# A change to a kernel

A Trainium2 kernel in raw Bass. Each change is traced through the code before it is run; then its result is given, and at the end why.

## The inputs

From the reference program:

~~~python
D_MODEL = 1024
BATCH = 1
SEQ = 512
DEPTH = 2
GRID_W = 64
CTX_LEN = 256
D_MIX = D_MODEL
BRANCH_W = D_MIX // 2
A_HEADS = 8
A_QK = BRANCH_W // (2 * A_HEADS)
A_V = 2 * A_QK
CONV_W = 3
C_HEADS = 8
C_HEAD_DIM = BRANCH_W // C_HEADS
NA_KH = 8
NA_KW = 16
D_GROUPS = 8
D_GROUP_W = BRANCH_W // D_GROUPS
Q_BLOCK = 128
ROPE_BASE = 10000.0
EPS = 1e-6
N_EVEN = (DEPTH + 1) // 2
N_ODD = DEPTH // 2
EVEN_IN = 8 * BRANCH_W
ODD_IN = 6 * BRANCH_W
N_MIXERS = 2
N_ATTN_LAYERS = (DEPTH + 1) // 2
N_SGU_LAYERS = DEPTH // 2
N_HEADS = 16
N_KV_HEADS = 4
HEAD_DIM = 64
Q_PER_KV = N_HEADS // N_KV_HEADS
WINDOW = 128
BLOCK = 128
Q_DIM = N_HEADS * HEAD_DIM
KV_DIM = N_KV_HEADS * HEAD_DIM
QKV_DIM = Q_DIM + 2 * KV_DIM
ALIBI_MAX_BIAS = 8.0
CHUNK = 128
SGU_HALF = 3 * D_MODEL
N_SGU_GROUPS = 8
SGU_GROUP_DIM = SGU_HALF // N_SGU_GROUPS
D_FF = 2816
CONV_WIDTH = 3
_drawn_inputs = setup_inputs
def setup_inputs(seed=0):
    out = dict(first_inputs(seed))
    for name, value in second_inputs(seed + 1).items():
        if name != "x":
            out[name + "_2"] = value
    return out
def setup_inputs(seed=0):
    import zlib
    import numpy as np
    out = dict(_drawn_inputs(seed))
    spreads = {}
    factors = {'lam_a': 8.0,
     'rpb_c': 6.061,
     'sgu_ln_g_2': 4.099,
     'sgu_ln_b_2': 8.0,
     'sgu_b_s_2': 2.931,
     'ffn_conv_b_2': 3.935}
    for name, (base, spread) in spreads.items():
        noise = np.random.default_rng([zlib.crc32(name.encode()), seed]).standard_normal(out[name].shape)
        drawn = base * np.exp(spread * noise) if base else spread * noise
        out[name] = __import__('jax').numpy.asarray(drawn.astype(out[name].dtype))
    for name, factor in factors.items():
        out[name] = (out[name] * factor).astype(out[name].dtype)
    return out
~~~

## The kernel

This version passes the check below. Parts that the changes do not touch are left out, as marked.

~~~python
import math
from contextlib import ExitStack
import numpy as np
import concourse.bass as bass
from concourse import mybir
from concourse.alu_op_type import AluOpType as ALU
ACT = mybir.ActivationFunctionType
AX = mybir.AxisListType.X
F32 = mybir.dt.float32
F32R = mybir.dt.float32r
ds = bass.ds
P = 128
D = 1024
KT = D // P
TX, TC = 512, 256
TA = TX + TC
WORK = 32768
RING = 3
# ... lines 19 to 31 left out
    at = 0
# ... lines 33 to 54 left out
def build_kernel(nc, dram, out):
    with ExitStack() as ctx:
# ... lines 57 to 63 left out
        whi = sb("whi", [P, RING, 2048])
# ... lines 65 to 95 left out
        ps = ctx.enter_context(nc.psum_tensor("ps", [P, 8, 512], F32))
        def place(name, at, shape, dtype=F32):
# ... lines 98 to 136 left out
        h2hi, h2lo = parts("h2hi", 0, [KT, TX]), parts("h2lo", 4096, [KT, TX])
# ... lines 138 to 169 left out
        rx, rc, sums = ps[:, 7, :], ps[:, 6, TC:2 * TC], ps[:, 6, 48:54]
# ... lines 171 to 173 left out
        raw_loaded = [sem(f"raw_loaded{i}") for i in range(RING)]
        split_done = sem("split_done")
        panel_done = sem("panel_done")
# ... lines 177 to 183 left out
        NORMS = ["pre0", "post0", "pre1", "post1", "mixpre0", "mixpost0", "ffnpre0", "ffnpost0",
                 "mixpre1", "mixpost1", "ffnpre1"]
        NORM = {k: i for i, k in enumerate(NORMS)}
        BY_TILE = {"pre1": 0}
        ADDS = KT - 2
        ADDED = {k: 0 if k == "pre1" else KT - 1 if "pre" in k else ADDS for k in NORMS}
        CTX_SQ, CTX_ADD = KT, KT - 1
        ADD_AT = {k: sum(ADDED[j] for j in NORMS[:i]) for i, k in enumerate(NORMS)}
# ... lines 192 to 199 left out
        C_AT = {"post0": 0, "pre1": KT}
        rx_copied = sem("root_copied")
        out_half = sem("out_last_half")
        cast_ahead = sem("second_panel_cast")
        n_full = {k: sem(f"{k}_full") for k in ("pre0", "pre1")}
# ... lines 205 to 211 stand in the diff
        rot_mm, rot_done = sem("rotated"), sem("rope_done")
        mod_in, mod1_in, mod_used, late_in = ([sem(f"mod_in{i}") for i in range(6)], sem("mod1_in"),
                                                sem("mod_used"), sem("late_in"))
        ea = {k: sem(f"even_{k}") for k in ("scores", "negmax", "exp", "probs", "transposed",
                                            "stack", "bank_shared", "copied", "pv", "out", "hi", "lo", "sq", "sums", "var", "root",
                                            "inverse", "spread", "normed", "mixed", "lam", "lam_exp")}
        oa = {k: sem(f"odd_{k}") for k in ("scores", "negmax", "exp", "transposed", "bank_shared",
                                           "copied", "copied_dve", "pv", "out", "hi", "lo", "bias_in", "bias",
                                           "inverse", "spread", "normed", "mixed_hi", "mixed_d", "mixed")}
        o_free = sem("odd_free")
        fo = {k: sem(f"fourier_{k}") for k in ("const", "folded", "half", "copied", "full", "out")}
        y_free = sem("out_panels_free")
        Y_AT = {"out0": 0, "out1": 4, "wo": 8, "ffn0_out": 12, "sgu_out": 20, "ffn1_out": 28}
        v_free = sem("v_copied")
        alibi_ready, dist_in = sem("alibi_ready"), sem("dist_in")
        sa = {k: sem(f"swa_{k}") for k in ("scores", "negmax", "exp", "transposed", "copied", "copied_dve", "pv", "out",
                                           "hi", "lo", "k_hi", "k_lo", "v_prev", "inverse", "spread", "scaled",
# ... lines 229 to 235 stand in the diff
        EVEN_UNITS = [(hp, t, a) for hp in range(4) for t in range(6) for a in range(2)]
        EVEN_MOVES = [2 if t < 4 else 1 for _, t, _ in EVEN_UNITS]
        moved = [sum(EVEN_MOVES[:u]) for u in range(len(EVEN_UNITS) + 1)]
        ROPE = [(side, j) for j in range(4) for side in range(2)]
        EV_BANK, OV_BANK = (0, 1, 4, 2, 3, 5), (0, 1, 2, 3, 4, 5)
        FOUR_BANK = (3, 4, 6, 7)
        WITH_PREV = [sum(1 for v in range(u) if v % 4) for u in range(17)]
# ... lines 243 to 249 left out
        def _(sp):
# ... lines 251 to 255 left out
            def load(phase, k, n):
                if n >= RING:
                    sp.wait_ge(panel_done, n - RING + 1)
                sp.dma_start(raw[:, n % RING, 0:WIDTH_OF[n]], dram[phase][k, :, :])\
                    .then_inc(raw_loaded[n % RING], 16)
# ... lines 261 to 280 left out
            def build_stack(hp):
                sp.wait_ge(ea["lo"], 2 * (hp + 1))
                if hp < 2:
                    sp.wait_ge(panel_done, 15 + hp)
# ... lines 285 to 319 left out
            for t in range(4):
                sp.wait_ge(n_post, FINAL_POST + t + 1)
# ... lines 322 to 324 left out
        def _(pe):
            def r(ap):
                return ap.bitcast(F32R)
            def mm3(o, lhi, llo, rhi, rlo, first, last, **kw):
                pe.matmul(o, r(lhi), r(rhi), start=first, stop=False, **kw)
                pe.matmul(o, r(lhi), r(rlo), start=False, stop=False, **kw)
                return pe.matmul(o, r(llo), r(rhi), start=False, stop=last, **kw)
            def w(n, hl, kt, width=256, at=0, cols=P):
                return (whi, wlo)[hl][:, n % RING, kt * width + at:kt * width + at + cols]
            def x_part(n, bank, j, kt, hi, lo, first, last):
                return mm3(ps[:, bank, :], w(n, 0, kt, at=j * P), w(n, 1, kt, at=j * P),
                           hi[:, kt, 0:TX], lo[:, kt, 0:TX], first, last)
            def ctx_part(n, bank, j, kt, hi, lo, first, last, **kw):
                return mm3(ps[:, bank, j * TC:(j + 1) * TC], w(n, 0, kt, at=j * P), w(n, 1, kt, at=j * P),
                           hi[:, kt, TX:TA], lo[:, kt, TX:TA], first, last, **kw)
            def feature_panel(n, banks, cbank, hi, lo, kts=range(KT), between=None):
                pe.wait_ge(split_done, n + 1)
                for j in range(2):
                    if j and between is not None:
                        between()
                    for i, kt in enumerate(kts):
# ... lines 346 to 348 left out
                last.then_inc(panel_done, 1)
            def paced_panel(n, banks, cbank, hi, lo, parts_made, kts=range(KT)):
                pe.wait_ge(split_done, n + 1)
                for i, kt in enumerate(kts):
                    pe.wait_ge(parts_made, i + 1)
                    x_part(n, banks[0], 0, kt, hi, lo, i == 0, i == KT - 1)
                    if cbank is not None:
                        ctx_part(n, cbank, 0, kt, hi, lo, i == 0, i == KT - 1)
                    last = x_part(n, banks[1], 1, kt, hi, lo, i == 0, i == KT - 1)
                if cbank is not None:
# ... lines 359 to 364 stand in the diff
                    pe.wait_ge(parts_made, kt + 1)
                    for i in range(2):
                        for j in range(2):
                            last = x_part(n + i, 2 * i + j, j, kt, hi, lo, kt == 0, kt == KT - 1)
                        if kt == KT - 1:
                            last.then_inc(panel_done, 1)
# ... lines 371 to 377 left out
            def token_panel(n, bank, tiles, hi, lo):
                pe.wait_ge(split_done, n + 1)
# ... lines 380 to 382 left out
                last.then_inc(panel_done, 1)
# ... lines 384 to 390 left out
            def wide_tile(n, half, bank, t, hi, lo):
                for kt in range(4 * half, 4 * half + 4):
                    last = wide_part(n, bank, t, kt, hi, lo)
                return last
            def wide_second_half(n, banks, hi, lo):
                pe.wait_ge(split_done, n + 1)
# ... lines 397 to 400 left out
                last.then_inc(panel_done, 1)
# ... lines 402 to 424 left out
            def column_sums(tile, tiles, first, last):
                for t in tiles:
                    done = pe.matmul(ps[:, 6, 48 + t:49 + t], tile[:, t * P:(t + 1) * P], ones[:, 0:1],
                                     start=first and t == tiles[0], stop=last, skip_group_check=True)
                return done
            def last_out_panel(n, banks, hi, lo, norm, kts=range(KT)):
                pe.wait_ge(split_done, n + 1)
# ... lines 432 to 438 left out
                last.then_inc(panel_done, 1)
# ... lines 440 to 479 left out
            def first_panel(kts):
                for kt in kts:
                    pe.wait_ge(n_ok["pre0"], kt + 1)
# ... lines 483 to 489 left out
            for g in range(4):
# ... lines 491 to 500 left out
                if g == 0:
                    pe.wait_ge(split_done, 1)
# ... lines 503 to 507 left out
            last.then_inc(panel_done, 1)
            def even_panel(e):
# ... lines 510 to 516 left out
                if e == 4:
                    pe.wait_ge(split_done, e + 1)
# ... lines 519 to 522 left out
                    last.then_inc(panel_done, 1)
# ... lines 524 to 580 left out
            def even_pv(p, half):
                hp, t, _ = EVEN_UNITS[2 * p]
# ... lines 583 to 628 left out
            def head_spread(t):
                pe.wait_ge(ea["inverse"], t + 1)
                if t:
                    pe.wait_ge(ea["normed"], t)
# ... lines 633 to 638 left out
            def out0_pair(i):
                kt = kts0[i]
                if i == 0:
                    pe.wait_ge(split_done, p0 + 2)
                    pe.wait_ge(ea["exp"], 96)
                pe.wait_ge(ea["mixed"], i + 1)
                for k in range(2):
                    for j in range(2):
                        x_part(p0 + k, 2 * k + j, j, kt, h1hi, h1lo, i == 0, i == KT - 1)
                        last = ctx_part(p0 + k, 4 + k, j, kt, h1hi, h1lo, i == 0 and j == 0, i == KT - 1,
                                        skip_group_check=True)
                    if i == KT - 1:
                        last.then_inc(panel_done, 1)
# ... lines 652 to 675 left out
            pe.wait_ge(n_sq, KT * NORM["post0"] + 2)
# ... lines 677 to 679 left out
            pe.wait_ge(n_sq, KT * NORM["post0"] + 4)
            pe.wait_ge(c_sq, CTX_SQ + 4)
            pe.wait_ge(split_done, p0 + 4)
# ... lines 683 to 692 left out
            last.then_inc(panel_done, 1)
# ... lines 694 to 713 left out
            pe.wait_ge(split_done, p0 + 9)
# ... lines 715 to 718 left out
            last.then_inc(panel_done, 1)
# ... lines 720 to 723 left out
            for t in range(2):
                for f in range(4):
# ... lines 726 to 730 left out
                    if f % 2:
                        last.then_inc(fo["half"], 1)
# ... lines 733 to 736 left out
            last.then_inc(fo["half"], 1)
# ... lines 738 to 831 left out
            pe.wait_ge(split_done, p0 + 2)
            pe.wait_ge(oa["exp"], 32)
            pe.wait_ge(oa["copied_dve"], 16)
            for i, kt in enumerate(kts1):
                if i == 2:
                    pe.wait_ge(oa["normed"], 1)
                    odd_spread(3)
                pe.wait_ge(oa["mixed_d"] if i < 4 else oa["mixed"], i % 4 + 1)
                for k in range(2):
                    for j in range(2):
                        last = x_part(p0 + k, 3 + 2 * k + j, j, kt, o1hi, o1lo, i == 0, i == KT - 1)
                    if i == KT - 1:
                        last.then_inc(panel_done, 1)
            pe.wait_ge(oa["normed"], 4)
            feature_panel(p0 + 2, (0, 1), None, o1hi, o1lo, kts1)
            pe.wait_ge(y_free, Y_AT["out1"] + 1)
            pe.wait_ge(n_sq, KT * NORM["post1"] + 2)
            last_out_panel(p0 + 3, (3, 4), o1hi, o1lo, "post1", kts1)
            pe.wait_ge(y_free, Y_AT["out1"] + 2)
# ... lines 851 to 857 stand in the diff
                s = k % 3
                pe.wait_ge(q_scaled, k - 2)
                feature_panel(p0 + k, (2 * s, 2 * s + 1), None, h2hi, h2lo)
            pe.wait_ge(q_scaled, 3)
            token_panel(p0 + 5, 4, 4, h2hi, h2lo)
            def swa_scores(u):
# ... lines 864 to 870 left out
                keys = slice((n - 1) * P + k0, (n - 1) * P + 256)
                for j in range(2):
                    for i in range(3):
                        for half in range(2):
                            rows = slice(64 * half, 64 * half + 64)
                            q = (sqh, sql)[i == 2][rows, 2 * g + j, n * P:(n + 1) * P]
                            k = skl[rows, g, keys] if i == 1 else r(whi[rows, SSTK[0], g * TX + keys.start:g * TX + keys.stop])
                            last = pe.matmul(ps[:, 2 * (u % 2) + half, j * 256 + k0:j * 256 + 256], q, k,
                                             start=i == 0, stop=i == 2)
                last.then_inc(sa["scores"], 1)
            def swa_transposes(u):
                pe.wait_ge(sa["exp"], 4 * (u + 1))
                for kt in range(0 if u % 4 else 1, 2):
                    if kt == 0:
                        pe.wait_ge(sa["copied"], WITH_PREV[u])
                    elif u:
# ... lines 887 to 890 left out
            def swa_pv(u):
# ... lines 892 to 898 left out
                for kt in range(0 if n else 1, 2):
                    for half in range(2):
                        last = pe.matmul(ps[64 * half:64 * half + 64, 6, u % 2 * 256:u % 2 * 256 + 256],
                                         (sv if kt else svp)[:, n - 1 + kt, g * 64:g * 64 + 64],
                                         spt[u % 2][:, kt, half * 256:half * 256 + 256],
                                         start=kt == (0 if n else 1), stop=kt == 1)
                last.then_inc(sa["pv"], 1)
            def swa_spread(u):
                pe.wait_ge(sa["inverse"], u + 1)
                if u:
                    pe.wait_ge(sa["scaled"], u)
                for j in range(2):
                    for half in range(2):
                        at = 32 + 4 * (u % 4) + 2 * half + j
                        to = u % 2 * 256 + j * P
                        last = pe.matmul(ps[64 * half:64 * half + 64, 7, to:to + P],
# ... lines 915 to 925 left out
                    swa_spread(u - 1)
            swa_spread(15)
            swa_pv(15)
            out_projection("wo", "mixpost0", h2hi, h2lo, sa["mixed"])
            last_sums("mixpost0")
# ... lines 931 to 937 stand in the diff
                for n in range(3, 22):
                    b = 2 * (n % 3)
                    pe.wait_ge(ff["scaled"], layer * FT + n - 2)
                    feature_panel(p0 + n, (b, b + 1), None, h2hi, h2lo)
                    if layer == 1 and 6 <= n < 14:
                        x_tokens(n - 6)
                pe.wait_ge(ff["scaled"], layer * FT + FT)
# ... lines 945 to 948 left out
            def x_tokens(g):
# ... lines 950 to 954 left out
                last.then_inc(xt["made"], 1)
            def final_out():
                p0 = FIRST["ffn1_out"]
                for p in range(FT // 2):
                    pe.wait_ge(split_done, p0 + p + 1)
                    pe.wait_ge(ff["gated"], FT + 2 * p + 2)
                    for t in range(4):
                        if (p, t) == (0, 3):
                            pe.wait_ge(xt["copied"], 8)
                        for i in range(2):
                            kt = 2 * p + i
                            for half in range(2):
                                at = i * D + half * 512
                                last = mm3(ps[:, 2 * t + half, :], mhi[:, kt, t * P:(t + 1) * P], mlo[:, kt, t * P:(t + 1) * P],
                                           whi[:, (p0 + p) % RING, at:at + 512], wlo[:, (p0 + p) % RING, at:at + 512],
                                           kt == 0, kt == FT - 1)
                        if p == FT // 2 - 1 or t == 3:
                            last.then_inc(panel_done, 1)
            def long_out(phase, norm, kts, gated, made=0):
                p0 = FIRST[phase]
                for i, (t, half) in enumerate(HALVES):
                    n = p0 + i
                    if half == 0 and t >= 4:
                        pe.wait_ge(y_free, Y_AT[phase] + t - 3)
                        pe.wait_ge(n_sq, KT * NORM[norm] + t - 3)
                    pe.wait_ge(split_done, n + 1)
                    if t < 2:
                        pe.wait_ge(gated, made + kts * (half + 1))
                    if (t, half) == (KT - 1, 1):
                        acc_sums(norm)
                    for kt in range(kts):
                        last = mm3(ps[:, t % 4, :], w(n, 0, kt, width=P), w(n, 1, kt, width=P),
                                   mhi[:, half * kts + kt, :], mlo[:, half * kts + kt, :],
                                   half == 0 and kt == 0, half == 1 and kt == kts - 1)
                    last.then_inc(panel_done, 1)
                last_sums(norm)
                spread(norm, range(4))
            ffn(0)
            p0 = FIRST["sgu_v"]
# ... lines 994 to 1001 stand in the diff
            pre_sums("mixpre1")
            pe.wait_ge(split_done, p0 + 3)
            for t in range(2):
                wide_tile(p0 + 2, 0, 4 + t, t, h2hi, h2lo)
            spread("mixpre1", range(4))
            wide_tile(p0 + 2, 0, 6, 2, h2hi, h2lo)
            pe.wait_ge(rx_copied, 3)
            wide_tile(p0 + 2, 0, 7, 3, h2hi, h2lo).then_inc(panel_done, 1)
            wide_second_half(p0 + 3, range(4, 8), h2hi, h2lo)
            for g in range(2, 6):
                base = 4 * (g % 2)
                pe.wait_ge(split_done, p0 + 2 * g + 1)
                for t in range(4):
                    pe.wait_ge(sg["v"], 4 * (g - 2) + t + 1)
                    last = wide_tile(p0 + 2 * g, 0, base + t, t, h2hi, h2lo)
                last.then_inc(panel_done, 1)
                wide_second_half(p0 + 2 * g + 1, range(base, base + 4), h2hi, h2lo)
# ... lines 1019 to 1024 left out
            for k in range(12):
# ... lines 1026 to 1030 left out
                feature_panel(p0 + k, (2 * s, 2 * s + 1), None, h2hi, h2lo)
                if k == 0:
                    pe.wait_ge(sg["normed"], 4)
# ... lines 1034 to 1045 left out
        def _(act):
            order = [0, 0]
            def step(ins):
                order[1] += 1
                ins.then_inc(act_order, 1)
                act.wait_ge(act_order, order[0] + order[1])
            def tell(ins, done, value):
                ins.then_inc(done, 1)
                act.wait_ge(done, value)
            def copy(o, in_, func=ACT.Identity, **kw):
                return act.activation(o, in_, func, **kw)
            def square(key, kt, src, **kw):
# ... lines 1058 to 1060 left out
                elif kt >= 2:
# ... lines 1062 to 1065 left out
            def ctx_square(i, kt, src):
                if kt >= 2:
                    act.wait_ge(c_acc, CTX_ADD + ADDS * i + max(1, kt - 2))
                elif i:
                    act.wait_ge(c_mm, 1)
                copy(sq[kt % 2][:, TX:TA], src, ACT.Square).then_inc(c_sq, 1)
            def norm_root(key, tiles=range(4)):
                act.wait_ge(n_mm, 2 * NORM[key] + 1)
                tell(copy(root[:, tiles[0]:tiles[-1] + 1], sums[:, tiles[0]:tiles[-1] + 1], ACT.Sqrt, bias=eps[:, 0:1],
                          scale=1.0 / D), n_rt, 2 * NORM[key] + 1)
            def ctx_root(i):
                act.wait_ge(c_mm, 2 * i + 1)
                tell(copy(root[:, 4:6], csums, ACT.Sqrt, bias=eps[:, 0:1], scale=1.0 / D), c_rt, 2 * i + 1)
            def hi_parts(key, hi, layer):
                for kt in range(KT):
                    full = sq[kt % 2]
                    act.wait_ge(n_full[key], kt + 1)
# ... lines 1083 to 1090 stand in the diff
                act.wait_ge(n_mm, 2 * NORM[key] + 2)
                tell(copy(rxs[:], rx), rx_copied, count)
            def mod_row(layer, k):
                n = 12 * layer + k
                act.wait_ge(mod_used, n + 1)
# ... lines 1096 to 1116 left out
            for kt in range(KT):
                full = sq[kt % 2]
                act.wait_ge(n_full["pre0"], 2 * (kt + 1))
                copy(h1hi[:, kt, TX:TA], full[:, TX:TA], bias=modc[0][:, kt, 1:2]).then_inc(n_hi["pre0"], 1)
                copy(h1hi[:, kt, 0:TX], full[:, 0:TX], bias=modc[0][:, kt, 0:1]).then_inc(n_hi["pre0"], 1)
                if kt < 6:
                    mod_row(0, kt + 2)
                elif kt == 6:
                    act.wait_ge(raw_loaded[1], 16)
                    copy(whi[:, 1, :].bitcast(F32R), raw[:, 1, :]).then_inc(cast_ahead, 1)
            def features_out(n, s, o, co, func=ACT.Identity, scale=1.0):
                act.wait_ge(panel_done, n + 1)
                step(copy(co, ps[:, 4 + s, :].rearrange("p (j n) -> p j n", j=2), func, scale=scale))
                return copy(o, ps[:, 2 * s:2 * s + 2, :], func, scale=scale)
            for e in range(8):
# ... lines 1132 to 1135 left out
                if e == 5:
                    for t in range(6):
                        if t < 5:
                            act.wait_ge(wide_done, t + 1)
                        else:
                            act.wait_ge(panel_done, e + 1)
# ... lines 1142 to 1162 left out
            for j in range(4):
                e = 8 + 2 * j
                act.wait_ge(panel_done, e + 1)
# ... lines 1166 to 1172 left out
                act.wait_ge(panel_done, e + 2)
# ... lines 1174 to 1234 left out
            def out_copy(phase, norm, dst, bias=None, banks=(0, 2, 0, 2)):
                act.preload_act_table(ACT.Sqrt)
                for k in range(4):
                    n, b = FIRST[phase] + k, banks[k]
                    for j in range(2):
                        if k == 3 and j == 0:
                            act.wait_ge(out_half, 2 if phase == "out1" else 3)
                        else:
                            act.wait_ge(panel_done, n + 1)
# ... lines 1244 to 1252 left out
            for k in range(4):
                n, s = FIRST["out0"] + k, k % 2
                if k < 3:
                    act.wait_ge(panel_done, n + 1)
# ... lines 1257 to 1260 left out
                if k == 3:
                    copy(y1[:, 6:8, 0:TX], ps[:, 2:4, :]).then_inc(y_free, 1)
                    norm_root("post0")
                    act.wait_ge(panel_done, n + 1)
# ... lines 1265 to 1270 left out
            for kt in range(KT):
                act.wait_ge(n_post, POST["post0"] + kt + 1)
# ... lines 1273 to 1275 left out
            def odd_out(k):
                b, s = k // 2, k % 2
                if b < 4 or b == 5:
                    act.wait_ge(panel_done, FIRST["odd"] + k + 1)
                if b == 4:
                    for t in range(3 * s, 3 * s + 3):
                        if t < 5:
                            act.wait_ge(wide_done, 6 + t)
                        else:
                            act.wait_ge(panel_done, FIRST["odd"] + 10)
# ... lines 1286 to 1298 left out
            for kt in range(KT):
                act.wait_ge(c_ok, C_AT["post0"] + kt + 1)
# ... lines 1301 to 1314 left out
            def odd_hi(hp):
                slot, at = OSTK[hp // 2], hp % 2 * TA
                act.wait_ge(panel_done, FIRST["odd"] + 11 + hp // 2)
                copy(whi[:, slot, at:at + TX].bitcast(F32R), oq[:, hp, :]).then_inc(oa["hi"], 1)
# ... lines 1319 to 1324 left out
            for b in range(4):
                act.wait_ge(fo["half"], b + 1)
# ... lines 1327 to 1330 left out
            act.wait_ge(fo["half"], 5)
            tell(copy(fourx[0:1, :], ps[0:1, 2, :]), fo["copied"], 5)
            p0 = FIRST["odd"]
            act.wait_ge(panel_done, p0 + 12)
# ... lines 1335 to 1372 left out
            for hp in range(4):
                act.wait_ge(oa["normed"], hp + 1)
# ... lines 1375 to 1385 left out
            for g in range(4):
                for half in range(2):
                    step(copy(skd[half * 64:half * 64 + 64, g, :], sk2[g % 2 * 64:g % 2 * 64 + 64, g // 2, :]))
                copy(whi[:, SSTK[0], g * TX:g * TX + TX].bitcast(F32R), skd[:, g, :]).then_inc(sa["k_hi"], 1)
# ... lines 1390 to 1411 left out
            def swa_hi(g):
                act.wait_ge(sa["scaled"], 4 * (g + 1))
                for t in range(2 * g, 2 * g + 2):
                    copy(h2hi[:, t, :], so[:, t, :]).then_inc(sa["mixed_hi"], 1)
# ... lines 1416 to 1428 left out
            def ffn(layer, post):
# ... lines 1430 to 1433 left out
                for n in range(FT):
                    s = n % 2
                    act.wait_ge(ff["scaled"], c0 + n + 1)
# ... lines 1437 to 1450 left out
            def x_tokens(g):
                act.wait_ge(xt["made"], g + 1)
# ... lines 1453 to 1461 left out
            def final_roots():
                act.preload_act_table(ACT.Sqrt)
                for t in range(4):
                    act.wait_ge(panel_done, N_PANELS + t)
# ... lines 1466 to 1470 left out
            def long_copy(phase, norm):
                p0 = FIRST[phase]
                act.preload_act_table(ACT.Sqrt)
                for t in range(KT):
                    act.wait_ge(panel_done, p0 + HALVES.index((t, 1)) + 1)
# ... lines 1476 to 1482 left out
            act.wait_ge(n_rt, 2 * NORM["mixpre1"] + 2)
            for g in range(6):
                for t in range(4):
                    if g and t < 3:
                        act.wait_ge(wide_done, 10 + 3 * (g - 1) + t + 1)
                    else:
                        act.wait_ge(panel_done, FIRST["sgu_v"] + 2 * g + 2)
                    copy(vtok[:, 4 * g:4 * g + 4, t, :],
                         ps[:, 4 * (g % 2) + t, :].rearrange("p (d n) -> p d n", d=4),
                         ACT.Gelu_apprx_tanh, scale=root[:, t:t + 1]).then_inc(sg["v"], 1)
# ... lines 1493 to 1504 left out
        def _(dve):
            order = [0, 0]
            def step(ins):
                order[1] += 1
                ins.then_inc(dve_order, 1)
                dve.wait_ge(dve_order, order[0] + order[1])
            def tell(ins, done, value):
                ins.then_inc(done, 1)
                dve.wait_ge(done, value)
            def split_at(n):
                if n < N_PANELS:
                    slot, width = n % RING, WIDTH_OF[n]
                    dve.wait_ge(raw_loaded[slot], 16 * (n // RING + 1))
# ... lines 1518 to 1520 left out
            def split_piece(n, i):
                slot, at = n % RING, slice(i * 512, i * 512 + 512)
                if i == 0:
                    dve.wait_ge(raw_loaded[slot], 16 * (n // RING + 1))
# ... lines 1525 to 1527 left out
            def add_square(key, kt):
                n = KT * NORM[key]
                dve.wait_ge(n_sq, n + kt + 1)
                a, b = (sq[0], sq[1]) if kt == 1 else (acc, sq[kt % 2])
                tell(dve.tensor_tensor(acc[:, 0:TX], a[:, 0:TX], b[:, 0:TX], ALU.add), n_acc, ADD_AT[key] + kt)
# ... lines 1533 to 1546 left out
            def pre_norm(key, hi, lo, mul, shift):
                dve.wait_ge(n_mm, 2 * NORM[key] + 2)
                def low(kt):
                    full = sq[kt % 2]
                    dve.wait_ge(n_hi[key], kt + 1)
                    dve.scalar_tensor_tensor(out=lo[:, kt, 0:TX], in0=full[:, 0:TX], scalar=shift(kt, 0),
                                             in1=hi[:, kt, 0:TX].bitcast(F32), op0=ALU.add, op1=ALU.subtract)\
                        .then_inc(n_ok[key], 1)
                for kt in range(KT):
                    full = sq[kt % 2]
                    if kt >= 2:
                        dve.wait_ge(n_ok[key], kt - 1)
                    dve.scalar_tensor_tensor(out=full[:, 0:TX], in0=x[:, kt, :], scalar=mul(kt, 0), in1=rx,
                                             op0=ALU.mult, op1=ALU.mult).then_inc(n_full[key], 1)
                    if kt:
                        low(kt - 1)
                low(KT - 1)
                dve.wait_ge(n_ok[key], KT)
            def ctx_pre_norm(hi, lo, mul, shift):
                dve.wait_ge(c_mm, 4)
                def low(kt):
                    dve.wait_ge(c_hi, kt + 1)
                    dve.scalar_tensor_tensor(out=lo[:, kt, TX:TA], in0=sq[kt % 2][:, TX:TA], scalar=shift(kt),
                                             in1=hi[:, kt, TX:TA].bitcast(F32), op0=ALU.add, op1=ALU.subtract)\
                        .then_inc(c_ok, 1)
                for kt in range(KT):
                    if kt >= 2:
                        dve.wait_ge(c_ok, C_AT["pre1"] + kt - 1)
                    dve.scalar_tensor_tensor(out=sq[kt % 2][:, TX:TA], in0=cx[:, kt, :], scalar=mul(kt), in1=rc,
                                             op0=ALU.mult, op1=ALU.mult).then_inc(c_full, 1)
                    if kt:
                        low(kt - 1)
                low(KT - 1)
                dve.wait_ge(c_ok, C_AT["pre1"] + KT)
            def normed(key, y, kt, mul):
                step(dve.scalar_tensor_tensor(out=y[:, kt, 0:TX], in0=y[:, kt, 0:TX], scalar=mul(kt), in1=rx,
# ... lines 1583 to 1604 stand in the diff
            step(dve.tensor_scalar(subl[:], par("subln", 0), 1.0 - LAM0, None, ALU.mult))
            step(dve.tensor_scalar(bq8[:, 0:2], par("b_qkv", 8, 2), -0.125, None, ALU.mult))
            dve.wait_ge(cond_ready, 1)
            for kt in range(1, KT):
                add_square("pre0", kt)
            for kt in range(1, KT):
                dve.wait_ge(c_sq, kt + 1)
                a, b = (sq[0], sq[1]) if kt == 1 else (acc, sq[kt % 2])
                tell(dve.tensor_tensor(acc[:, TX:TA], a[:, TX:TA], b[:, TX:TA], ALU.add), c_acc, kt)
            dve.wait_ge(raw_loaded[0], 16)
            step(dve.tensor_copy(whi[:, 0, :].bitcast(F32R), raw[:, 0, :]))
            norm_inverse("pre0", 6)
            tell(dve.tensor_tensor(wlo[:, 0, :].bitcast(F32R), raw[:, 0, :], whi[:, 0, :], ALU.subtract), split_done, 1)
            def modulation(layer, a, b, count):
                cols = ps[:, 6, 64 * layer:64 * layer + 48].rearrange("p (k c) -> p k c", c=2)
                for c in range(2):
                    tell(dve.tensor_tensor(modc[layer][:, a:b, c], cols[:, a:b, c],
                                           par("b_mod", 24 * layer + a, b - a), ALU.add), mod_ready, count + c)
            def input_scale(layer):
                for c in range(2):
                    step(dve.scalar_tensor_tensor(out=amul[:, :, c], in0=modc[layer][:, 8:16, c], scalar=1.0,
                                                  in1=par("pre", 8 * layer, 8), op0=ALU.add, op1=ALU.mult))
            def output_scale(layer):
                for c in range(2):
                    step(dve.tensor_tensor(gmul[:, :, c], modc[layer][:, 16:24, c], par("post", 8 * layer, 8), ALU.mult))
            def paired(ap, g):
                return ap.rearrange("p (r k) -> p r k", r=2)[:, :, 2 * g:2 * g + 2]
            def modulation_pair(g):
                dve.wait_ge(mod_cols, 2 * g + 2)
                cols = ps[:, 3 if g % 2 == 0 else 6, 0:32].rearrange("p (r k c) -> p r k c", r=2, c=2)
                made = modc[0][:, 0:16, :].rearrange("p (r k) c -> p r k c", r=2)
                tell(dve.tensor_tensor(made[:, :, 2 * g:2 * g + 2, :], cols[:, :, 2 * g:2 * g + 2, :],
# ... lines 1637 to 1641 left out
            def first_low(kt):
                full = sq[kt % 2]
                dve.wait_ge(n_hi["pre0"], 2 * (kt + 1))
# ... lines 1645 to 1733 left out
            for u, (hp, t, a) in enumerate(EVEN_UNITS):
# ... lines 1735 to 1741 left out
                dve.scalar_tensor_tensor(out=p[:, 0, 0:n], in0=p[:, 1, 0:n], scalar=stat[:, 16 + i:17 + i],
                                         in1=p[:, 0, 0:n], op0=ALU.mult, op1=ALU.add).then_inc(ea["probs"], 1)
# ... lines 1744 to 1783 left out
            dve.wait_ge(n_mm, 2 * NORM["post0"] + 2)
# ... lines 1785 to 1799 left out
                tell(dve.tensor_tensor(cx[:, kt, :], cx[:, kt, :], y1c[:, kt, :], ALU.add), c_ok, C_AT["post0"] + kt + 1)
# ... lines 1801 to 1813 left out
            dve.tensor_tensor(fold[:, :, 1:256], oud[:, :, 1:256], mirrored, ALU.add).then_inc(fo["folded"], 1)
            dve.tensor_tensor(fold[:, :, 257:512], oud[:, :, 1:256], mirrored, ALU.subtract).then_inc(fo["folded"], 1)
# ... lines 1816 to 1863 left out
                tell(dve.tensor_tensor(oot[:, hp, :], oot[:, hp, :], ps[:, (0, 1, 2, 0)[hp], :], ALU.mult), oa["normed"], hp + 1)
# ... lines 1865 to 1913 left out
            for k in range(5):
                s = k % 3
                dst = sq8[:, 2 * k:2 * k + 2, :] if k < 4 else sk2[:]
                dve.wait_ge(panel_done, p0 + k + 1)
# ... lines 1918 to 1928 left out
            def swa_max(u):
# ... lines 1930 to 1936 left out
                for q in range(4):
                    dve.tensor_tensor_reduce(out=scr[:, q, k0:256], in0=scr[:, q, k0:256], in1=alibi[:, 4 * g + q, k0:256],
                                             scale=1.0, scalar=nsink[:, q:q + 1], op0=ALU.add, op1=ALU.min,
# ... lines 1940 to 1949 left out
            def swa_scaled(u):
# ... lines 1951 to 1954 left out
                dve.tensor_tensor(o, o, ps[:, 7, u % 2 * 256:u % 2 * 256 + 256].rearrange("p (j n) -> p j n", j=2), ALU.mult)\
                    .then_inc(sa["scaled"], 1)
# ... lines 1957 to 1962 left out
            dve.wait_ge(panel_done, p0 + 6)
# ... lines 1964 to 1983 left out
            def ffn(layer, post, y, copied, mul):
                p0 = FIRST[f"ffn{layer}_in"]
                c0 = layer * FT
                pre = f"ffnpre{layer}"
# ... lines 1988 to 1997 left out
                for n in range(FT):
                    s, b = n % 2, 2 * (n % 3)
                    dve.wait_ge(panel_done, p0 + n + 1)
# ... lines 2001 to 2069 left out
            for k in range(12):
                split_at(p0 + k + 2)
                dve.wait_ge(panel_done, p0 + k + 1)
# ... lines 2073 to 2081 left out
            for t in range(4):
                dve.wait_ge(n_rt, FINAL_ROOT + t + 1)
# ... lines 2084 to 2091 left out
                for i, piece in enumerate(x_tok[0] if t == 0 else [whole[t]]):
                    n = piece.shape[1]
                    ins = dve.tensor_tensor(o[:, at:at + n], o[:, at:at + n], piece, ALU.add)
                    at += n
                    tell(ins, n_post, FINAL_POST + t + 1) if at == D else step(ins)
        @block.gpsimd
        def _(pool):
# ... lines 2099 to 2101 left out
            def lo_part(done, count, hi, full, out):
                pool.tensor_tensor(out.bitcast(F32R), full, hi, ALU.subtract).then_inc(done, 1)
                pool.wait_ge(done, count)
            pool.wait_ge(sg["ws"], 1)
            pool.wait_ge(consts_in, 48)
            def masked_bias(hp):
                pool.wait_ge(oa["bias_in"], 16 * (hp + 1))
                v = bias_t[hp % 2].rearrange("p a r n -> p (a r) n")
                pool.tensor_tensor(v, mask64[:].unsqueeze(1).broadcast_to([P, 30, 64]), v, ALU.subtract)\
                    .then_inc(oa["bias"], 1)
                pool.wait_ge(oa["bias"], hp + 1)
            for hp in range(4):
                masked_bias(hp)
                if hp == 2:
                    pool.wait_ge(fo["out"], 4)
                    for f in range(4):
# ... lines 2118 to 2124 stand in the diff
                pool.tensor_scalar(alibi[:, n, :], small[:, :], slope, None, ALU.mult).then_inc(alibi_ready, 1)
            pool.wait_ge(alibi_ready, N_HEADS)
            pool.wait_ge(v_free, 4)
            pool.tensor_copy(svp[:], sv[:, 0:3, :]).then_inc(sa["v_prev"], 1)
            pool.wait_ge(sa["v_prev"], 1)
            pool.memset(svp[0:1, :, :], 0.0).then_inc(sa["v_prev"], 1)
def _constants():
# ... lines 2132 to 2154 left out
    scale = 1 / math.sqrt(TX * 64)
    cos_t, sin_t = (np.cos(b) * scale).astype(f), (np.sin(b) * scale).astype(f)
# ... lines 2157 to 2245 left out
~~~

## The check

Each version is built for the chip and then run in the instruction-level simulator with its race detector on. The run must end, and the outputs must be finite and agree with the reference within bounds. A version can fail by a data race, a semaphore race, a deadlock, NaN or inf, wrong values, a read of memory that it has not written, or a refusal by the build. The simulator fills memory that was never written with NaN and refuses most reads of bytes that still belong to an earlier tile.

## Change 1, to the kernel above

~~~diff
--- before.py
+++ after.py
@@ -205,7 +205,9 @@
         n_hi = {k: sem(f"{k}_hi") for k in NORMS if "pre" in k}
         n_ok = {k: sem(f"{k}_done") for k in NORMS if "pre" in k}
         n_post = sem("post_norm_done")
-        POST = {k: KT * i for i, k in enumerate(k for k in NORMS if "post" in k)}
+        POSTS = [k for k in NORMS if "post" in k]
+        JOINED = {k: 0 if k in ("post0", "ffnpost1") else 1 for k in POSTS}
+        POST = {k: sum(KT + JOINED[j] for j in POSTS[:i]) for i, k in enumerate(POSTS)}
         e_free, zed, cb_in, sg_in, b_free = (sem(n) for n in ("e_free", "z_made", "cb_copied",
                                                               "gate_b_made", "b_made"))
         b_read = sem("b_banks_read")
@@ -229,7 +231,7 @@
                                            "mixed_hi", "mixed")}
         ff = {k: sem(f"ffn_{k}") for k in ("scaled", "tap", "taps", "gelu", "gated")}
         xt = {k: sem(f"x_tokens_{k}") for k in ("made", "copied")}
-        FINAL_ROOT, FINAL_POST = 2 * len(NORMS), KT * len(POST)
+        FINAL_ROOT, FINAL_POST = 2 * len(NORMS), sum(KT + JOINED[k] for k in POSTS)
         q_scaled, u_scaled = sem("qk_scaled"), sem("sgu_u_scaled")
         sg = {k: sem(f"sgu_{k}") for k in ("v", "moments", "root", "normed", "gelu", "gated",
                                            "rowsum", "ws", "rows_copied", "uhalf")}
@@ -359,6 +361,25 @@
                     for i, kt in enumerate(kts):
                         last = ctx_part(n, cbank, 1, kt, hi, lo, i == 0, i == KT - 1)
                 last.then_inc(panel_done, 1)
+            def joined_pair(n, hi, lo, parts_made):
+                pe.wait_ge(split_done, n + 2)
+                for _ in range(6):
+                    pe.matmul(ps[:, 5, :], r(w(n, 0, 0)), r(whi[:, n % RING, 0:512]), start=True, stop=True)
+                for half in range(2):
+                    at = slice(256 * half, 256 * half + 256)
+                    pe.wait_ge(parts_made, half + 1)
+                    for i in range(2):
+                        for j in range(2):
+                            mm3(ps[:, 2 * i + j, at], w(n + i, 0, 0, at=j * P), w(n + i, 1, 0, at=j * P),
+                                hi[:, 0, at], lo[:, 0, at], half == 0, False, skip_group_check=True)
+                for kt in range(1, KT):
+                    pe.wait_ge(parts_made, kt + 2)
+                    for i in range(2):
+                        for j in range(2):
+                            last = mm3(ps[:, 2 * i + j, :], w(n + i, 0, kt, at=j * P), w(n + i, 1, kt, at=j * P),
+                                       hi[:, kt, :], lo[:, kt, :], False, kt == KT - 1, skip_group_check=True)
+                        if kt == KT - 1:
+                            last.then_inc(panel_done, 1)
             def paced_pair(n, hi, lo, parts_made):
                 pe.wait_ge(split_done, n + 2)
                 for kt in range(KT):
@@ -851,7 +872,7 @@
             last_sums("post1")
             spread("post1", range(4))
             p0 = FIRST["qkv"]
-            paced_pair(p0, h2hi, h2lo, n_ok["mixpre0"])
+            joined_pair(p0, h2hi, h2lo, n_ok["mixpre0"])
             pre_sums("mixpre0")
             feature_panel(p0 + 2, (4, 5), None, h2hi, h2lo, between=lambda: spread("mixpre0", range(4)))
             for k in (3, 4):
@@ -931,7 +952,7 @@
             spread("mixpost0", range(4))
             def ffn(layer):
                 p0 = FIRST[f"ffn{layer}_in"]
-                paced_pair(p0, h2hi, h2lo, n_ok[f"ffnpre{layer}"])
+                joined_pair(p0, h2hi, h2lo, n_ok[f"ffnpre{layer}"])
                 pre_sums(f"ffnpre{layer}")
                 feature_panel(p0 + 2, (4, 5), None, h2hi, h2lo,
                               between=lambda: spread(f"ffnpre{layer}", range(4)))
@@ -994,8 +1015,11 @@
             for kt in range(KT):
                 if kt % 4 == 0:
                     pe.wait_ge(split_done, p0 + kt // 4 + 1)
-                pe.wait_ge(n_ok["mixpre1"], kt + 1)
                 for t in range(4):
+                    if kt == 0 and t % 2 == 0:
+                        pe.wait_ge(n_ok["mixpre1"], t // 2 + 1)
+                    elif kt and t == 0:
+                        pe.wait_ge(n_ok["mixpre1"], kt + 2)
                     last = wide_part(p0 + kt // 4, t, t, kt, h2hi, h2lo)
                 if kt % 4 == 3:
                     last.then_inc(panel_done, 1)
@@ -1083,8 +1107,9 @@
                     copy(hi[:, kt, 0:TX], full[:, 0:TX], bias=modc[layer][:, kt, 0:1]).then_inc(n_hi[key], 1)
             def scaled_parts(key, after, gain):
                 for kt in range(KT):
-                    act.wait_ge(n_post, POST[after] + kt + 1)
-                    copy(h2hi[:, kt, :], x[:, kt, :], scale=gain(kt)).then_inc(n_hi[key], 1)
+                    for at in (slice(0, 256), slice(256, 512)) if kt == 0 else (slice(0, 512),):
+                        act.wait_ge(n_post, POST[after] + (1 + at.start // 256 if kt == 0 else kt + 2))
+                        copy(h2hi[:, kt, at], x[:, kt, at], scale=gain(kt)).then_inc(n_hi[key], 1)
                     square(key, kt, x[:, kt, :])
                 norm_root(key)
             def root_copy(key, count):
@@ -1583,22 +1608,38 @@
                                               op0=ALU.mult, op1=ALU.mult))
                 tell(dve.tensor_tensor(x[:, kt, :], x[:, kt, :], y[:, kt, 0:TX], ALU.add), n_post, POST[key] + kt + 1)
             def post_then_scaled(post, y, copied, mul, pre, gain):
-                def low(kt):
-                    dve.wait_ge(n_hi[pre], kt + 1)
-                    dve.scalar_tensor_tensor(out=h2lo[:, kt, :], in0=x[:, kt, :], scalar=gain(kt),
-                                             in1=h2hi[:, kt, :].bitcast(F32), op0=ALU.mult, op1=ALU.subtract)\
+                def scaled(kt, at=slice(0, TX)):
+                    step(dve.scalar_tensor_tensor(out=y[:, kt, at], in0=y[:, kt, at], scalar=mul(kt), in1=rx[:, at],
+                                                  op0=ALU.mult, op1=ALU.mult))
+                def added(kt, done, at=slice(0, TX)):
+                    tell(dve.tensor_tensor(x[:, kt, at], x[:, kt, at], y[:, kt, at], ALU.add), n_post, POST[post] + done)
+                def low(kt, made, at=slice(0, TX)):
+                    dve.wait_ge(n_hi[pre], made)
+                    dve.scalar_tensor_tensor(out=h2lo[:, kt, at], in0=x[:, kt, at], scalar=gain(kt),
+                                             in1=h2hi[:, kt, at].bitcast(F32), op0=ALU.mult, op1=ALU.subtract)\
                         .then_inc(n_ok[pre], 1)
                 norm_inverse(post)
                 dve.wait_ge(y_free, Y_AT[copied] + (KT if y is y2 else 4))
                 dve.wait_ge(n_mm, 2 * NORM[post] + 2)
-                for kt in range(KT):
-                    normed(post, y, kt, mul)
-                    if kt:
-                        low(kt - 1)
-                    if kt >= 2:
+                left, right = slice(0, 256), slice(256, 512)
+                scaled(0, left)
+                added(0, 1, left)
+                scaled(0, right)
+                low(0, 1, left)
+                added(0, 2, right)
+                scaled(1)
+                low(0, 2, right)
+                added(1, 3)
+                for kt in range(1, KT):
+                    if kt + 1 < KT:
+                        scaled(kt + 1)
+                    low(kt, kt + 2)
+                    if kt + 1 < KT:
+                        added(kt + 1, kt + 3)
+                    if 2 <= kt < 6:
                         add_square(pre, kt - 1)
-                low(KT - 1)
-                add_square(pre, KT - 1)
+                for kt in range(5, KT):
+                    add_square(pre, kt)
             step(dve.memset(eps[:], EPS))
             dve.wait_ge(params_in, 32)
             dve.memset(cs[:], 0.0).then_inc(cond_ready, 1)
@@ -2118,7 +2159,7 @@
                         pool.wait_ge(oa["mixed_hi"], f + 1)
                         pool.tensor_tensor(o1lo[:, 4 + f, :], ogd[:, f, :], o1hi[:, 4 + f, :].bitcast(F32), ALU.subtract)\
                             .then_inc(oa["mixed_d"], 1)
-            pool.wait_ge(n_ok["mixpre0"], KT)
+            pool.wait_ge(n_ok["mixpre0"], KT + 1)
             pool.wait_ge(dist_in, 16)
             for n in range(N_HEADS):
                 slope = 2.0 ** (-8.0 * (n // 4 * 4 + SWA_ORDER[n % 4] + 1) / N_HEADS)
~~~

### Trace

1. Hunks in order.
- POSTS, JOINED and POST: offsets on the semaphore `n_post`.
- FINAL_POST: the end offset of `n_post`.
- `joined_pair`: new PE function. Writes bank 5 (six matmuls) and banks 0-3, reads slots `n % RING` and `(n+1) % RING`, waits on `parts_made`.
- qkv and ffn calls: `paced_pair` becomes `joined_pair`.
- sgu_v: waits on `n_ok["mixpre1"]` move inside the `t` loop.
- `scaled_parts`: ACT writes `h2hi[:, 0]` in two halves, so nine `n_hi` increments.
- `post_then_scaled`: DVE works on x, y and h2lo, with kt 0 in halves; the squares are added on a new schedule.
- pool: waits for KT+1 on `n_ok["mixpre0"]`.

2. Offsets. NORMS yields post0, post1, mixpost0, ffnpost0, mixpost1. The JOINED values are 0,1,1,1,1, so POST is 0, 8, 17, 26, 35 and FINAL_POST is 44. The key "ffnpost1" matches nothing and is harmless. The printed `normed` tells `POST[key] + kt + 1`, eight increments, which suits post0. The joined function tells `done` = 1 (left), 2 (right), 3 (kt 1), then `kt + 3` for kt = 1..6, that is 4..9. Nine increments agree with KT+1, and 8 + 4*9 = 44. Each tell waits its own value, so the values meet exactly.

3. ACT against these values. For kt 0, `1 + at.start // 256` gives 1 then 2; for kt >= 1, `kt + 2` gives 3..9. Could ACT read an unadded part of x? The left copy reads columns 0:256 after `added(0, 1, left)`; DVE then writes only 256:512. `square(key, 0, ...)` reads the whole row, but stands behind the wait for 2. For kt 7, 9 is told by `added(7, 9)`. Closed.

4. DVE against `n_hi`. `low(0, 1, left)` waits 1, `low(0, 2, right)` waits 2, and `low(kt, kt + 2)` waits 3..9. ACT's increments come in that order, and the Trainium skill describes the ScalarE queue as strict FIFO. Each low reads the `h2hi` columns that the matching copy wrote and an x row whose add DVE already waited for through `tell`. y is scaled through `step`, so the add that follows sees it. `scaled(0, right)` between the adds touches only right columns. Slices of `rx`, one PSUM input per instruction, are legal: y and x lie elsewhere.

5. Can DVE and ACT deadlock over `sq`? The exact wait of `square` is left out; the buffers demand that square kt follow add max(1, kt-2), as printed for `ctx_square`.
- kt=1: `scaled(2)`, `low(1,3)`, `added(2,4)`, no add.
- kt=2: `low(2,4)` needs copy 2, behind square 1, which needs no add. Then add 1 waits for square 1.
- kt=3: low needs square 2, which needs add 1: done. Add 2 follows.
- kt=5: low needs square 4, which needs add 2: done. Then add 4 waits for square 4, already run.
- kt=6: low needs square 5 and so add 3, issued at kt=4. No add here.
- kt=7: low needs copy 7, behind square 6, which needs add 4, issued at kt=5. No scaled, no added.
- Tail: adds 5, 6, 7. Square 7 needs add 5, whose operand square 5 is ready; add 7 waits for square 7.
The loop adds 1..4 and the tail 5..7: seven, equal to `KT - 1` in ADDED. `add_square` tells `ADD_AT[key] + kt` in rising order. Under the buffer-derived wait no cycle forms.

6. PE sums in `joined_pair`. Half 0: `parts_made` >= 1, then each bank `2*i + j` takes columns 0:256 with start on the first of three matmuls. Half 1: `parts_made` >= 2, start False on 256:512. Does the second half add onto stale data? By the Trainium skill's PSUM page, a first matmul clears the written bits of the whole bank on its quadrants, and a later one without it overwrites where the bit is clear, then adds. Half 0's start cleared the bank and its writes set only columns 0:256, so half 1's first matmul overwrites and its next two add. No second start arrives in that bank. kt = 1..7 then add full width, with waits `kt + 2` = 3..9, and the last stops. `skip_group_check=True` is given on every piece. The correct rows are read: hi and lo of kt 0, columns `at`.

7. panel_done. At kt 7 the increment falls after i=0's two banks and again after i=1's, so panels n and n+1 give two, as `paced_pair` did. Both are PE increments in program order. `split_done >= n + 2` covers both slots.

8. Warm-up matmuls. Operands are `whi[:, n % RING, 0:128]` and `0:512`, finite data split under the satisfied wait; the output is 512 fp32, one bank. Bank 5 is now written before any `parts_made` wait, so is an older reader possibly active?
- qkv: the out1 pairs used banks 3..6; `pe.wait_ge(y_free, Y_AT["out1"] + 2)` precedes `last_sums`, and the step of four from out0 to out1 in Y_AT means copies k=0 and k=1, the latter holding banks 5 and 6, are complete. The last panel uses (3, 4). ACT's remaining reads are there and in bank 6's sums.
- ffn 0: scores use banks 0-3, pv bank 6 and spreads bank 7. Any transposes in bank 5 must be copied into `spt` before `swa_pv(15)` reads it on PE, though its waits are left out. `out_copy` defaults to banks 0-3; the call for wo is left out.
- ffn 1: `long_out` uses `t % 4`; its wait for `gated` at kts*2 follows consumption of the last SGU panels.
Afterwards PE itself overwrites bank 5 in `feature_panel(p0 + 2, (4, 5), ...)`, in order with start. During the warm-ups DVE reads bank 7 only. No collision is found.

9. WAR on `h2hi` and banks 0-3. The first ACT copy follows `n_post` +1, after `dve.wait_ge(n_mm, 2 * NORM[post] + 2)`, which PE signals behind the projection's matmuls. Banks 0-3 are first written after `n_ok` >= 1, which follows DVE's full `y_free` wait (KT or 4), so the old outputs are copied. Closed.

10. sgu_v. For kt 0, t=0 waits 1 and t=2 waits 2: tiles 0,1 lie in columns 0:256 and 2,3 in 256:512. For kt >= 1, t=0 waits kt+2, at most 9. For kt 0, t=1 and 3, neither branch fires and none is needed. No start flag changes.

11. Pool. The `n_ok["mixpre0"]` total is 9 and the wait is 9, so alibi work still begins after the last low. No other `n_ok` wait on these keys is printed; any in left-out lines cannot be judged.

12. Weighing. The riskiest new access is the early warm-up write to bank 5; for qkv it is closed by the `y_free` wait at `Y_AT["out1"] + 2`, for ffn by consumption of bank 5 before PE's earlier operands. The counts 9, 44 and seven adds agree, and the half-bank start is sound. The forecast is a pass, with residual doubt in unprinted waits.

Verdict before the run: it passes the check (chance of passing: 86 in 100).

### Result

The version passed the check.

## Why change 1 passed

A near version read memory that it had not written, or went out of bounds:

~~~text
RuntimeError: Attempt to read data for sbuf tensor final_109 (id: 88) accessed memory that's potentially conflicting with
  - h2hi_106 (line 98, 
~~~

From that version to this one:

~~~diff
--- before.py
+++ after.py
@@ -232,5 +232,5 @@
         ff = {k: sem(f"ffn_{k}") for k in ("scaled", "tap", "taps", "gelu", "gated")}
         xt = {k: sem(f"x_tokens_{k}") for k in ("made", "copied")}
-        FINAL_ROOT, FINAL_POST = 2 * len(NORMS), KT * len(POST)
+        FINAL_ROOT, FINAL_POST = 2 * len(NORMS), sum(KT + JOINED[k] for k in POSTS)
         q_scaled, u_scaled = sem("qk_scaled"), sem("sgu_u_scaled")
         sg = {k: sem(f"sgu_{k}") for k in ("v", "moments", "root", "normed", "gelu", "gated",
~~~

The rule comes from the code: the end of one semaphore's count must equal the sum of its increments. `post0` raises `n_post` 8 times and the other four post norms 9 each, because `added(0, 1, left)` and `added(0, 2, right)` split the first tile. The total is 8 + 4·9 = 44, which `sum(KT + JOINED[k] for k in POSTS)` gives. The output waits `sp.wait_ge(n_post, FINAL_POST + t + 1)` are then 45 to 48, values that only the final tiles' adds can reach.

The near version kept `KT * len(POST)`, 40. Its waits were 41 to 44. `mixpost1` alone counts 36 to 44, so every output wait was met before the final adds began. The message says a read of `final_109` met memory potentially conflicting with `h2hi_106`. The reader is likely the output DMA of `sp`, though the truncated message does not name it. The same constant also emptied DVE's own `tell(ins, n_post, FINAL_POST + t + 1)` of ordering.

In the kernel before the change every post norm counted 8, so 5·8 = 40 was exact there. The passing version has no such fault. The half-bank start in `joined_pair` is sound by the Trainium skill's PSUM page; the simulator pass does not settle the chip.

The trace in hindsight. The forecast was right. Step 2 decided it, by summing 8 and four nines to 44 against the new `FINAL_POST`. It stopped at the producer and never followed the count to the waits of `sp` at 45 to 48, and step 12 ranked the bank 5 warm-up above it. Step 5 rested on a wait in `square` that is left out. Step 8 rested in part on left-out transposes, on the left-out `out_copy` call and on the unprinted tail of the SGU. The pass shows the simulator met no deadlock over `sq` and no bank 5 conflict; it proves neither for the chip.

To carry over. When a change adds increments to a semaphore shared by successive phases, recompute every phase offset and the end constant, then check that the last consumer's wait cannot be met by an earlier phase's increments.
